# A change to a kernel

A Trainium2 kernel in raw Bass. Each change is traced through the code before it is run; then its result is given, and at the end why.

## The inputs

From the reference program:

~~~python
D_MODEL = 1024
BATCH = 1
SEQ = 256
DEPTH = 1
PLE_DIM = 256
HEAD_DIM = 64
FOX_HEADS = 8
RWKV_HEADS = 8
FOX_WIDTH = FOX_HEADS * HEAD_DIM
RWKV_WIDTH = RWKV_HEADS * HEAD_DIM
MIX_WIDTH = FOX_WIDTH + RWKV_WIDTH
Q_BLOCK = 128
DECAY_LORA = 64
ICLR_LORA = 64
GATE_LORA = 128
FOX_IN = 4 * FOX_WIDTH + FOX_HEADS
RWKV_IN = 3 * RWKV_WIDTH + DECAY_LORA + ICLR_LORA + GATE_LORA
IN_WIDTH = FOX_IN + RWKV_IN
FOX_SPLIT_IDX = (FOX_WIDTH, 2 * FOX_WIDTH, 3 * FOX_WIDTH, 4 * FOX_WIDTH)
RWKV_SPLIT_IDX = (RWKV_WIDTH, 2 * RWKV_WIDTH, 3 * RWKV_WIDTH,
                  3 * RWKV_WIDTH + DECAY_LORA, 3 * RWKV_WIDTH + DECAY_LORA + ICLR_LORA)
N_EXPERTS = 32
TOP_K = 4
EXPERT_FF = 1024
SWIGLU_LIMIT = 7.0
SWIGLU_ALPHA = 1.702
MOE_BLOCK = 256
NORM_EPS = 1e-6
GN_EPS = 64e-5
kernel_name = "fox_rwkv7_hybrid_moe_ple_block"
~~~

The reference program's inputs, by name, type and shape:

~~~text
x: float32 [1, 256, 1024]
p: float32 [1, 1, 256, 256]
mix_norm: float32 [1, 1024]
w_in: float32 [1, 1024, 3848]
fox_f_bias: float32 [1, 8]
fox_q_norm: float32 [1, 64]
fox_k_norm: float32 [1, 64]
rwkv_mu: float32 [1, 1792]
rwkv_w0: float32 [1, 512]
rwkv_w2: float32 [1, 64, 512]
rwkv_a0: float32 [1, 512]
rwkv_a2: float32 [1, 64, 512]
rwkv_g2: float32 [1, 128, 512]
rwkv_k_k: float32 [1, 512]
rwkv_k_a: float32 [1, 512]
rwkv_r_k: float32 [1, 8, 64]
rwkv_ln_w: float32 [1, 512]
rwkv_ln_b: float32 [1, 512]
w_out: float32 [1, 1024, 1024]
moe_norm: float32 [1, 1024]
w_router: float32 [1, 1024, 32]
b_router: float32 [1, 32]
w_gu: float32 [1, 32, 1024, 2048]
b_gu: float32 [1, 32, 2048]
w_down: float32 [1, 32, 1024, 1024]
b_down: float32 [1, 32, 1024]
ple_norm: float32 [1, 1024]
w_ple_gate: float32 [1, 1024, 1024]
w_ple_proj: float32 [1, 256, 1024]
final_norm: float32 [1024]
~~~

## The kernel

This version passes the check below. Parts that the changes do not touch are left out, as marked.

~~~python
from contextlib import ExitStack
import concourse.bass as bass
from concourse import mybir
F32 = mybir.dt.float32
F16 = mybir.dt.float16
I32 = mybir.dt.int32
ALU = mybir.AluOpType
ACT = mybir.ActivationFunctionType
AX = mybir.AxisListType
P = 128
D = 1024
SEQ = 256
TB = SEQ // P
KD = D // P
PLE = 256
HD = 64
NHEAD = 8
NJ = NHEAD * HD // P
# ... lines 19 to 29 left out
SLOTS = 64
NCH = SEQ // SLOTS
NITEM = NE + SEQ * TOPK // SLOTS
IW = NITEM + 1
NSLOT = 6
PW = 512
FAR = 1000.0
PLACE = (8, 9, 0, 1, 2, 10, 3, 6, 11, 7, 4, 5, 12, 13, 14)
NEXTRA = 3
NHALF = 7
PAD = -3.0e38
FOXW, RW0 = NHEAD * HD, 4 * NHEAD * HD + NHEAD
ZP = [(RW0 + 3 * FOXW, 256), (RW0 + FOXW, PW), (RW0, PW), (RW0 + 2 * FOXW, PW),
      (0, PW), (FOXW, PW), (3 * FOXW, PW), (2 * FOXW, PW)]
Z_PIECE = [0] * 2 + [1] * 4 + [2] * 4 + [3] * 4 + [4] * 4 + [5] * 4 + [6] * 4
NZ = len(Z_PIECE)
N_SHIFT = 14
Z_DONE = [2, 6, 10, 14, 18, 22, 26, NZ + 3]
def layout(spec):
    at, out = 0, {}
    for name, n in spec:
        out[name] = (at, at + n)
        at += n
    return out, at
CONST, NCONST = layout([("blk", P), ("inclT", CH), ("strictT", CH), ("m0", CH)]
                       + [(f"m{k}T", CH) for k in range(6)]
                       + [("eye", CH), ("causal", P), ("reset", SEQ), ("tri", P), ("ones", SEQ),
                          ("iota_s", 2 * SLOTS), ("delta", NHEAD), ("iota_i", IW), ("thr", 1), ("fold", NE), ("fold8", NHEAD), ("eval", P),
                          ("far", P)])
PARAM, NPARAM = layout([("mix", KD), ("moe", KD), ("ple", KD), ("mu", N_SHIFT), ("w0", NJ), ("a0", NJ), ("k_k", NJ),
                        ("k_a", NJ), ("r_k", NJ), ("ln_w", NJ), ("ln_b", NJ), ("qn", 1), ("kn", 1), ("fb", 1), ("ident", P)])
# ... lines 61 to 68 stand in the diff
MIX_ORDER += [("x", 0), ("sc", 0), ("u", 0), ("sc", 1), ("d", 0), ("zh", 28), ("z", 28), ("y", 0)]
for _c in range(1, NC):
    MIX_ORDER += [("x", _c), ("pt", _c - 1), ("u", _c), ("o", _c - 1)] + [("sc", _c + 1), ("d", _c)] * (_c < NC - 1) + [("y", _c)]
MIX_ORDER += [("pt", NPAIR - 1), ("o", NPAIR - 1)]
PE_STEPS = ([f"hT{k}" for k in range(KD)] + ["z0", "z1"] + [f"z{n}" for n in range(2, 7)] + ["uwua"]
            + [f"z{n}" for n in range(7, 10)] + ["g", "ssk"] + [f"z{n}" for n in range(10, 18)] + ["bn"])
PE_STEPS += [f"{kind}{n}" for kind, n in MIX_ORDER if kind not in ASIDE]
PE_STEPS += ["var", "xo00", "xo01", "T00", "xo10", "T01", "xo11", "T10", "lt0", "T11", "lg0", "lt1", "lg1", "rank", "pp0", "pp2",
             "rrT", "grT", "count", "pos", "ri", "gi", "ei"]
ON_VECTOR = {"ma": ["at"], "aa": ["aa", "mq1", "cen"], "qsq": ["qsq"], "ffa": ["ffabs"], "fc": ["fc"],
             "qn": ["qn", "ksqf"], "kn": ["kn"]}
ON_SCALAR = {"qss": ["qln"], "kss": ["kln"], "qexp": ["qrs"], "kexp": ["krs"],
             "ff": ["ffh"], "ffe": ["ffe", "ffl"], "fg": ["fg"]}
mixv, mixa = [], []
for kind, n in MIX_ORDER:
    mixv += ON_VECTOR.get(kind, [])
    mixa += ON_SCALAR.get(kind, [])
    if kind == "z":
        mixa += [f"z{n}"]
    elif kind == "q":
        mixv += [f"mq{n + 1}"] * (n < 5) + {3: ["mks"], 5: ["mki"]}.get(n, [])
        mixa += [f"q{n}"] + {1: ["kp"], 2: ["vp"], 4: ["bp"]}.get(n, [])
    elif kind in ("t", "tt"):
        mixv += [f"t{n}"] * (kind == "t") + [f"tt{n}"]
    elif kind == "sc":
        mixv += [f"mx{n}"]
        mixa += [f"p{n}"]
    elif kind == "pt":
        mixv += [f"pr{n}"]
        mixa += [f"pt{n}"]
    elif kind == "o":
# ... lines 100 to 104 left out
    elif kind in ("x", "y"):
        mixa += [f"{kind}{n}"]
DVE_STEPS = (["init", "hn0", "hn1"] + [f"hT{k}" for k in range(0, KD, 2)]
# ... lines 108 to 111 left out
ACT_STEPS = (["ssq0", "rstd0", "ssq1", "rstd1"] + [f"hT{k}" for k in range(1, KD, 2)]
# ... lines 113 to 115 left out
def fox_rwkv7_moe_ple(nc, t, out):
    with ExitStack() as ctx:
# ... lines 118 to 121 left out
        PS = ctx.enter_context(nc.psum_tensor("PS", [P, 8, 512], F32))
        PSF = PS[:, :, :].rearrange("p b n -> p (b n)")
        ring = sb("ring", [P, NSLOT, KD * PW])
        con = sb("con", [P, NCONST])
        prm = sb("prm", [P, NPARAM])
        xq = sb("xq", [P, TB * D])
        hT = sb("hT", [P, KD, SEQ])
        B = sb("B", [P, 15, D])
# ... lines 130 to 134 left out
        wff = sb("wff", [P, KD, NHEAD])
        wr = sb("wr", [P, KD, NE])
        brt = sb("brt", [P, NE])
        S = sb("S", [P, 2, NJ * HD])
# ... lines 139 to 163 left out
        def bank(b, w=512):
            return PS[:, b, 0:w]
        def banks16(b):
            return PSF[:, b * 512:b * 512 + 1024].rearrange("p (g c) -> p g c", g=16)
        def two(b):
            return PSF[:, b * 512:b * 512 + 1024]
        xs = xq[:, :].rearrange("p (b d) -> p b d", b=TB)
        QT = xq[:, 0:D].rearrange("p (j t) -> p j t", j=NJ)
        KT = xq[:, D:2 * D].rearrange("p (j t) -> p j t", j=NJ)
        scale_x = [B[:, PLACE[b], 0:P] for b in range(TB)]
        AR = B[:, PLACE[10]:PLACE[10] + 2, :].rearrange("p a n -> p (a n)").rearrange("p (g s c) -> p g s c", g=16, s=2)
        rzf = rz[:, :, :].rearrange("p a b -> p (a b)")[:, 0:1024]
        att = [a[:, 0:768].rearrange("p (h n) -> p h n", h=2) for a in (rzf, lora)]
        attT = flat(1)[:, 0:768]
        mixT = hT
        PP = B[:, 12, :].rearrange("p (b n) -> p b n", b=TB)
        extra = [B[:, 4 * a:4 * a + 4, :].rearrange("p a n -> p (a n)") for a in range(NEXTRA)]
        h2T = B[:, 12:14, :].rearrange("p a n -> p (a n)").rearrange("p (k t) -> p k t", k=KD)
        wgate = ring[:, 3:5, :]
        gfin = ring[:, 5, 0:D]
        gate, junk = ring[:, 0, 0:2 * D], ring[:, 1, :]
        wproj0 = hT[:, :, :].rearrange("p a b -> p (a b)")[:, 0:2 * PW].rearrange("p (k n) -> p k n", k=2)
        wproj1 = B[:, 13, 0:PW], B[:, 13, PW:2 * PW]
        centre = XU[:, 0, 0:CH]
        pTt = XU[:, :, :].rearrange("p a n -> p (a n)").rearrange("p (k t) -> p k t", k=2)
        ht2 = hT[:, :, :].rearrange("p a b -> p (a b)")
        dead = CONST["blk"][0]
        bdn = con[:, dead:dead + PW]
        early = (B[:, 13, 0:PW], B[:, 13, PW:2 * PW], LZ[:, :, :].rearrange("p a b -> p (a b)"),
                 con[:, dead + PW:dead + 2 * PW], FG[:, 2:4, :].rearrange("p a b -> p (a b)"), stash[:, 8 * PW:9 * PW])
        kept = stash[:, 0:8 * PW]
        NEARLY, KEPT_ITEM = len(early), 17
        e_g, e_s, e_l, e_act = (ht2[:, 512 * a:512 * a + 512] for a in range(4))
        fv2 = FV[:, :, :].rearrange("p a b -> p (a b)")
# ... lines 198 to 204 stand in the diff
        GTs = rzf[:, 512:768]
        LT = [rzf[:, 512 + b * P:512 + (b + 1) * P] for b in range(TB)]
        OHB = rzf[:, 768:768 + SLOTS]
        ysb = B[:, 14, 0:512]
        Xg = B[:, 14, 512:1024]
        LG = S[:, 1, 0:72].rearrange("p (b e) -> p b e", b=TB)
        LGR = S[:, 1, 72:144].rearrange("p (b e) -> p b e", b=TB)
        TOP = S[:, 1, 144:160].rearrange("p (b n) -> p b n", b=TB)
        CK = LZ[:, :, :].rearrange("p a b -> p (a b)")[:, 0:3 * P]
        SCORES = (6, 0, 6, 0)
        STATE_X, STATE_U, STATE_D, STATE_Y = (4 * 512 + SEQ * n for n in (0, 1, 0, 2))
        R = S[:, 0, :].rearrange("p (s e) -> p s e", e=NE)
        RR = aT.rearrange("p (s e) -> p s e", e=NE)
        RRT, GRT = lora[:, 0:SEQ], lora[:, SEQ:2 * SEQ]
        SEL4 = lora[:, 2 * SEQ:3 * SEQ].rearrange("p (b n) -> p b n", b=TB)
        OH = lora[:, 768:768 + IW]
        EF = lora[:, 848:848 + IW]
        s_x = [sem(f"x{b}_landed") for b in range(TB)]
        s_prm = sem("parameters_landed")
        s_in = sem("constants_landed")
        s_aux = sem("small_weights_landed")
        s_slot = [sem(f"slot{i}_landed") for i in range(NSLOT)]
        s_bd = sem("b_down_landed")
        s_x2 = sem("x_again_landed")
        s_bt = sem("expert_bias_landed")
        s_we = [sem(f"expert_piece{q}_landed") for q in range(6)]
        s_odd = [sem(f"odd_expert_piece{q}_landed") for q in range(3, 6)]
        s_early = sem("kept_item_first_rows_landed")
        s_kept = sem("kept_item_second_piece_landed")
        s_ple = sem("layer_projection_landed")
# ... lines 235 to 238 left out
        s_dve = sem("vector_steps_done")
        s_act = sem("scalar_steps_done")
# ... lines 241 to 253 left out
        s_glu = sem("glu_clamped")
        s_sig = sem("glu_sigmoid_done")
        s_eact = sem("expert_activation_done")
        s_atp = sem("activation_transposed")
        s_aT = sem("transposed_activation_in_sbuf")
        s_ysb = sem("expert_output_in_sbuf")
        s_scat = sem("expert_output_added")
        s_tpe = sem("tail_tensor_steps_done")
        s_tdve = sem("tail_vector_steps_done")
        s_tact = sem("tail_scalar_steps_done")
        s_out = sem("output_stored")
        def value(names):
            return {n: i + 1 for i, n in enumerate(names)}
        pe_at = value(PE_STEPS)
        dve_at, act_at = value(DVE_STEPS), value(ACT_STEPS)
        TPE_STEPS = ["s0", "s1", "pl1", "t00", "t01", "t10", "gate0", "t11", "gate1", "gate2", "gate3", "gate4"]
        TDVE_STEPS = ["x300", "x301", "hT00", "x310", "x311", "hT10", "half0", "half1",
                      "gp0", "x40", "gp1", "x41", "part0", "out00", "out01", "gp2", "x42", "gp3", "x43", "gain10", "sum1", "part1",
                      "gp4", "x44", "sq4", "out11"]
        TACT_STEPS = ["hT01", "sq00", "sq01", "ln0", "rstd0", "hT11", "sq10", "sq11", "ln1", "rstd1", "gate0", "sq0",
                      "gate1", "sq1", "lnA", "rstdA", "gate2", "sq2", "gate3", "sq3", "gate4", "lnB", "rstdB", "out10"]
        tpe_at, tdve_at, tact_at = value(TPE_STEPS), value(TDVE_STEPS), value(TACT_STEPS)
        tables = {"dve": (DVE_STEPS, s_dve), "act": (ACT_STEPS, s_act), "pe": (PE_STEPS, s_pe),
                  "tdve": (TDVE_STEPS, s_tdve), "tact": (TACT_STEPS, s_tact), "tpe": (TPE_STEPS, s_tpe)}
        done = dict.fromkeys(tables, 0)
        def finish(ins, who, name):
            names, s = tables[who]
            assert names[done[who]] == name, (who, names[done[who]], name)
            done[who] += 1
            ins.then_inc(s, 1)
        block = ctx.enter_context(nc.Block())
# ... lines 285 to 296 stand in the diff
                    sp.dma_start(lora[:, :], t["lora"]).then_inc(s_aux, 16)
                    sp.dma_start(wff[:, :, :], t["wff"].rearrange("p (k n) -> p k n", k=KD)).then_inc(s_aux, 16)
                    sp.dma_start(wr[:, :, :], t["wr"].rearrange("p (k n) -> p k n", k=KD)).then_inc(s_aux, 16)
                    sp.dma_start(brt[:, :], t["brt"]).then_inc(s_aux, 16)
            def first_item(q):
                sp.dma_start(ring[:, q, :], t["we"][0, q]).then_inc(s_we[q], 16)
            def after(n):
                sp.wait_ge(s_pe, pe_at[f"z{n}"])
            after(1)
            piece(6, t["wz6"], PW)
            after(5)
            piece(7, t["wz7"], PW)
            after(9)
            first_item(2)
            after(13)
            first_item(3)
            sp.dma_start(kept, t["we"][KEPT_ITEM, 1]).then_inc(s_kept, 16)
            after(17)
            sp.dma_start(ring[:, 4, :], t["wo"][0]).then_inc(s_slot[4], 16)
            after(21)
            sp.dma_start(ring[:, 5, :], t["wo"][1]).then_inc(s_slot[5], 16)
            after(23)
            first_item(0)
            after(NZ + 2)
            first_item(1)
            sp.wait_ge(s_pe, pe_at[f"sc{NPAIR - 1}"])
            sp.dma_start(xq[:, :], t["x"]).then_inc(s_x2, 16)
            sp.wait_ge(s_pe, pe_at[f"y{NC - 1}"])
            for a in range(2):
                sp.dma_start(extra[a], t["we"][1, 3 + a]).then_inc(s_odd[a], 16)
            sp.wait_ge(s_dve, dve_at[f"o{NPAIR - 1}"])
# ... lines 328 to 339 left out
            sp.dma_start(extra[2], t["we"][1, 5]).then_inc(s_odd[2], 16)
# ... lines 341 to 346 left out
            def place(q, odd):
                return extra[q - 3] if odd and q >= 3 else ring[:, q, :]
            def landed(q, odd):
                return s_odd[q - 3] if odd and q >= 3 else s_we[q]
            half = KD * PW // 2
# ... lines 352 to 393 left out
            in_turn(2 * EARLY + 2, False, range(3))
            in_turn(2 * EARLY + 3, True)
            with sp.Fori(EARLY, KEPT_ITEM // 2 - 2) as p:
                in_turn(2 * p + 4, False)
                in_turn(2 * p + 5, True)
            in_turn(KEPT_ITEM - 1, False)
            in_turn(KEPT_ITEM, True, kept_item=True)
            sp.wait_ge(s_used, 6 * KEPT_ITEM + 1)
            for k in range(2):
                sp.dma_start(wproj1[k], t["wproj"][1, :, k * PW:(k + 1) * PW]).then_inc(s_ple1, 16)
            with sp.Fori(KEPT_ITEM // 2 - 1, pairs) as p:
                in_turn(2 * p + 4, False)
                in_turn(2 * p + 5, True)
            for q in range(2):
                sp.wait_ge(s_used, 12 * last_pair + (q + 4))
                sp.dma_start(wgate[:, q, :], t["wgate"][q]).then_inc(s_gate[q], 16)
            sp.wait_ge(s_used, 12 * last_pair + 6)
            sp.dma_start(gfin, t["gfin"]).then_inc(s_gf, 16)
            def store(b, q):
                sp.dma_start(out[:, b, q * PW:(q + 1) * PW], xs[:, b, q * PW:(q + 1) * PW]).then_inc(s_out, 16)
            sp.wait_ge(s_tdve, tdve_at["out00"])
            store(0, 0)
            sp.wait_ge(s_tdve, tdve_at["out01"])
            store(0, 1)
            sp.wait_ge(s_tact, tact_at["out10"])
            store(1, 0)
            sp.wait_ge(s_tdve, tdve_at["out11"])
            store(1, 1)
            sp.wait_ge(s_out, 16 * 4)
        @block.tensor
        def _(pe):
# ... lines 425 to 430 stand in the diff
                pe.wait_ge(s_dve, dve_at[f"hn{b}"])
                for k in range(KD):
# ... lines 433 to 443 stand in the diff
                        pe.wait_ge(s_act, act_at["kln"])
                    elif n > NZ:
                        pe.wait_ge(s_act, act_at["kln"])
                        pe.wait_ge(s_act, act_at[f"z{NZ - 3}"])
                piece = Z_PIECE[n] if n < NZ else 7
                first = n >= NZ or n == 0 or Z_PIECE[n - 1] != piece
                if first and n != NZ:
                    pe.wait_ge(s_slot[piece % NSLOT], 16 * (piece // NSLOT + 1))
                if n == NZ:
                    pe.wait_ge(s_aux, 64)
                width = ZP[piece][1]
                w = ring[:, piece % NSLOT, 0:KD * width].rearrange("p (k c) -> p k c", k=KD)
# ... lines 456 to 461 stand in the diff
                        rows = slice(NE * (k % 4), NE * (k % 4) + NE)
                        four = wff[:, k // 4 * 4:k // 4 * 4 + 4, :].rearrange("p k n -> p (k n)")
                        mm = pe.matmul(PS[rows, z_bank(n), 0:SEQ], four, hT[:, k, :], start=(k < 4), stop=(k >= 4))
                    else:
                        b = n - NZ - 1
                        mm = pe.matmul(bank(z_bank(n)), hT[:, k, b * P:(b + 1) * P], w[:, k, :], **flags)
                if 1 in halves:
                    fin(mm, f"z{n}")
            def sums(b0, src, name):
                for j in range(NJ):
                    mm = pe.matmul(PS[:, b0 + j // 2, (j % 2) * SEQ:(j % 2 + 1) * SEQ], blk, src[:, j, :],
                                   start=True, stop=True)
                fin(mm, name)
            for n in range(7):
                z(n)
            pe.wait_ge(s_act, act_at["lz"])
            pe.wait_ge(s_aux, 64)
            for j in range(NJ):
                cols = slice((j % 2) * SEQ, (j % 2 + 1) * SEQ)
                pe.matmul(PS[:, 4 + j // 2, cols], lora[0:64, j * P:(j + 1) * P], LZ[0:64, 0, :], start=True, stop=True)
                mm = pe.matmul(PS[:, 6 + j // 2, cols], lora[64:P, j * P:(j + 1) * P], LZ[64:P, 0, :],
                               start=True, stop=True)
            fin(mm, "uwua")
            for n in range(7, 10):
                z(n)
            pe.wait_ge(s_act, act_at["swaa"])
            for j in range(NJ):
                mm = pe.matmul(PS[:, 4 + j // 2, (j % 2) * SEQ:(j % 2 + 1) * SEQ],
                               lora[:, FOXW + j * P:FOXW + (j + 1) * P], LZ[:, 1, :], start=True, stop=True)
            fin(mm, "g")
# ... lines 492 to 512 left out
            pe.wait_ge(s_act, act_at["nk"])
            sums(6, b4(7), "bn")
            def columns(i, k, bit):
                return lambda rows, g: level_half(i, k, bit)[rows, g]
            def ar(s):
                return lambda rows, g: AR[rows, g, s, :]
            def masked(rows, g):
                return lora[rows, g * CH:(g + 1) * CH]
            def matrices(kind):
                if kind == "ma":
                    pe.wait_ge(s_act, act_at["g"])
                    pe.wait_ge(s_dve, dve_at["tildes"])
                    fin(per_head((4, blocks(4), ar(0), 1), (6, blocks(4), ar(1), 0)), "ma0")
                elif kind == "aa":
                    pe.wait_ge(s_dve, dve_at["at"])
                    fin(per_head((4, ar(0), blocks(4), 1), (6, blocks(4), ar(0), 0)), "aa0")
                elif kind == "ff":
                    pe.wait_ge(s_act, act_at[f"z{NZ}"])
                    fin(pe.matmul(PS[0:NHEAD, z_bank(NZ), SEQ:2 * SEQ], c_("fold8"), ff4, start=True, stop=True), "ff0")
                elif kind == "qss":
                    pe.wait_ge(s_dve, dve_at["qsq"])
                    pe.wait_ge(s_act, act_at["z21"])
                    sums(0, rzf.rearrange("p (j t) -> p j t", j=NJ), "qss0")
                elif kind == "kss":
                    pe.wait_ge(s_dve, dve_at["ksqf"])
                    pe.wait_ge(s_dve, dve_at["mks"])
                    sums(2, rzf.rearrange("p (j t) -> p j t", j=NJ), "kss0")
            def level(kind, k):
                if kind == "q":
                    pe.wait_ge(s_dve, dve_at[f"mq{k}"])
                    if k > 1:
                        pe.wait_ge(s_dve, dve_at[f"tt{k - 1}"])
                    beside = ()
                    if k == 1:
# ... lines 547 to 552 stand in the diff
                        pe.wait_ge(s_act, act_at["vp"])
                        beside = ((2, blocks(1), ar(0), 0),)
                    elif k == 4:
                        pe.wait_ge(s_act, act_at["kp"])
                        pe.wait_ge(s_dve, dve_at["tt3"])
                        beside = ((4, blocks(4), eye, 0),)
                    elif k == 5:
                        pe.wait_ge(s_act, act_at[f"z{NZ - 1}"])
                        beside = ((0, blocks(1), ar(1), 0),)
                    fin(per_head((6, masked, blocks(8), 1), *beside), f"q{k}")
                elif kind == "t":
                    pe.wait_ge(s_act, act_at[f"q{k}"])
                    fin(per_head((6, blocks(14), columns(q_at(k), k, 0), 1), (7, blocks(q_at(k)), columns(14, k, 1), 0), n=CH // 2), f"t{k}")
                else:
                    pe.wait_ge(s_act, act_at[f"q{k}"])
                    fin(per_head((7, blocks(q_at(k)), columns(14, k, 1), 0), n=CH // 2), f"tt{k}")
            def heads(kind, j):
                both = [(2 * j + h2, slice(64 * h2, 64 * h2 + 64)) for h2 in range(2)]
                if kind == "sc":
                    b0 = SCORES[j]
                    if j == 0:
                        pe.wait_ge(s_dve, dve_at["fc"])
                        pe.wait_ge(s_dve, dve_at["kn"])
                        pe.wait_ge(s_act, act_at["q5"])
                    elif j == 1:
                        pe.wait_ge(s_dve, dve_at["mki"])
                    for h2, (h, rows) in enumerate(both):
                        r = slice(rows.start, rows.start + 8)
                        a = CONST["delta"][0] + h
                        pe.matmul(PS[:, b0 + h2, 0:3 * P], con[r, a:a + 1].to_broadcast([8, P]), CK[r, :],
                                  start=True, stop=False, skip_group_check=True)
# ... lines 584 to 588 left out
                elif kind == "pt":
                    pe.wait_ge(s_dve, dve_at[f"pr{j}"])
                    if j == 0:
                        pe.wait_ge(s_act, act_at[f"z{NZ + 1}"])
                        pe.wait_ge(s_act, act_at[f"z{NZ + 2}"])
# ... lines 594 to 599 left out
                else:
                    pe.wait_ge(s_act, act_at[f"pt{j}"])
# ... lines 602 to 607 left out
            def state(kind, c):
# ... lines 609 to 623 left out
                if kind == "x":
                    if c == 0:
                        pe.wait_ge(s_dve, dve_at[f"tt{max(LEVELS)}"])
                        pe.wait_ge(s_act, act_at["bp"])
                    else:
                        pe.wait_ge(s_dve, dve_at[f"s{c - 1}"])
                    mm = both(STATE_X, [(ar_(0), of(S, c % 2)), (blk_(2), blk_(3))])
                elif kind == "u":
                    pe.wait_ge(s_act, act_at[f"x{c}"])
# ... lines 633 to 636 left out
                else:
                    pe.wait_ge(s_dve, dve_at[f"u{c}"])
                    if c:
                        pe.wait_ge(s_act, act_at[f"y{c - 1}"])
                    mm = both(STATE_Y, [(of(S, c % 2), ar_(1)), (of(XU, 1), blk_(12)), (blk_(3), blk_(13))])
                fin(mm, f"{kind}{c}")
            for kind, n in MIX_ORDER:
                if kind == "zh":
                    z(n, halves=(0,))
                elif kind == "z":
                    z(n, halves=(1,) if ("zh", n) in MIX_ORDER else (0, 1))
# ... lines 648 to 655 left out
            def w_out(b, q, ks):
                w = ring[:, 4 + q, :].rearrange("p (k c) -> p k c", k=KD)
                for k in ks:
                    mm = pe.matmul(bank(2 * q + b), mixT[:, k, b * P:(b + 1) * P], w[:, k, :],
                                   start=(k == 0), stop=(k == KD - 1))
                return mm
            fox, rwkv = range(NJ), range(NJ, KD)
            pe.wait_ge(s_dve, dve_at[f"o{NPAIR - 1}"])
            pe.wait_ge(s_slot[4], 32)
            w_out(0, 0, fox)
            pe.wait_ge(s_dve, dve_at["vsq"])
            sums(6, b4(1), "var")
            pe.wait_ge(s_slot[5], 32)
            w_out(0, 1, fox)
            w_out(1, 0, fox)
            w_out(1, 1, fox)
            def x_transposes(b, q):
                pe.wait_ge(s_dve, dve_at[f"xo{b}{q}"])
                for k in range(4):
                    a = (4 * q + k) * P
                    mm = pe.transpose(PS[:, 4 + 2 * b + q, k * P:(k + 1) * P], xs[:, b, a:a + P], ident)
                fin(mm, f"T{b}{q}")
            def logits(b, ks):
                for k in ks:
                    rows = slice(NE * (k % 4), NE * (k % 4) + NE)
                    mm = pe.matmul(PS[rows, b, 0:P], wr[:, k, :], h2T[:, k, b * P:(b + 1) * P], start=(k < 4), stop=(k >= 4))
                return mm
            def folded(b):
                pe.wait_ge(s_dve, dve_at[f"lt{b}"])
                fin(pe.matmul(PS[:, b, P:P + NE], LT[b], c_("fold"), start=True, stop=True), f"lg{b}")
            pe.wait_ge(s_dve, dve_at["mix"])
            fin(w_out(0, 0, rwkv), "xo00")
            fin(w_out(0, 1, rwkv), "xo01")
            x_transposes(0, 0)
            fin(w_out(1, 0, rwkv), "xo10")
            x_transposes(0, 1)
            fin(w_out(1, 1, rwkv), "xo11")
# ... lines 693 to 705 stand in the diff
                if k == 1:
                    fin(mm, f"pp{2 * b}")
            def project_late(b, k):
                mm = pe.matmul(bank(6 + b), pTt[:, k, b * P:(b + 1) * P], wproj1[k], start=(k == 0), stop=(k == 1))
                if b == 1 and k == 1:
                    finish(mm, "tpe", "pl1")
            pe.wait_ge(s_dve, dve_at["sel0"])
            pe.matmul(PS[:, 4, 0:NE], c_("tri"), R[:, 2, :], start=True, stop=True)
            pe.matmul(PS[:, 4, NE:2 * NE], c_("ones")[:, 0:P], R[:, 2, :], start=True, stop=False)
            pe.wait_ge(s_ple, 32)
            project(0, 0)
            pe.wait_ge(s_dve, dve_at["sel1"])
            fin(pe.matmul(PS[:, 4, NE:2 * NE], c_("tri"), R[:, 3, :], start=False, stop=True), "rank")
            project(0, 1)
            def rows4(i):
                return RR[:, i:i + 4, :].rearrange("p a b -> p (a b)")
            def overflow_rows():
                pe.wait_ge(s_act, act_at["pp2"])
                pe.wait_ge(s_dve, dve_at["rr"])
                for b in range(TB):
                    mm = pe.transpose(PS[:, 2, b * P:(b + 1) * P], rows4(4 * b), ident)
                fin(mm, "rrT")
                for b in range(TB):
                    mm = pe.transpose(PS[:, 3, b * P:(b + 1) * P], rows4(8 + 4 * b), ident)
                fin(mm, "grT")
                for b in range(TB):
                    mm = pe.matmul(PS[:, 5, 0:1], SEL4[:, b, :], c_("ones")[:, 0:1], start=(b == 0), stop=(b == 1))
                fin(mm, "count")
            def overflow_places():
                pe.wait_ge(s_dve, dve_at["valid"])
                fin(pe.matmul(PS[:, 0, 0:1], c_("tri"), col[:, 20:21], start=True, stop=True), "pos")
            def overflow_tables():
                pe.wait_ge(s_dve, dve_at["oh"])
                pe.wait_ge(s_act, act_at["grT"])
# ... lines 740 to 754 left out
            def gather(n):
                pe.wait_ge(s_sel, n)
                for b in range(TB):
                    for h in range(2):
                        mm = pe.matmul(PS[64 * h:64 * h + 64, 6, :], PM[:, b, :], xs[:, b, 512 * h:512 * h + 512],
# ... lines 760 to 780 left out
            def product(i, odd, q, bank_, lhs, first, kept_item=False, behind=False, halved=False, front=None):
                weights = extra[q - 3] if odd and q >= 3 else ring[:, q, :]
# ... lines 783 to 794 left out
                elif odd:
                    pe.wait_ge(s_odd[q - 3], 8 * i + 8)
# ... lines 797 to 889 left out
            def last_transposes(b, q):
                pe.wait_ge(s_tdve, tdve_at[f"x3{b}{q}"])
                for k in range(4):
                    a = (4 * q + k) * P
                    mm = pe.transpose(PS[:, 4 + q, k * P:(k + 1) * P], xs[:, b, a:a + P], ident)
                finish(mm, "tpe", f"t{b}{q}")
            def gates(b, q, ks, c0=0, c1=PW):
                w = wgate[:, q, :].rearrange("p (k c) -> p k c", k=KD)
                for k in ks:
                    mm = pe.matmul(PS[:, 2 * q + b if c0 == 0 else 4, 0:c1 - c0], hT[:, k, b * P:(b + 1) * P], w[:, k, c0:c1],
                                   start=(k == 0), stop=(k == KD - 1))
# ... lines 901 to 911 left out
            finish(gates(0, 1, range(KD)), "tpe", "gate1")
            pe.wait_ge(s_tdve, tdve_at["hT10"])
            pe.wait_ge(s_tact, tact_at["hT11"])
            finish(gates(1, 0, range(KD)), "tpe", "gate2")
            finish(gates(1, 1, range(KD), 0, 256), "tpe", "gate3")
            finish(gates(1, 1, range(KD), 256, 512), "tpe", "gate4")
        @block.scalar
        def _(act):
# ... lines 920 to 929 left out
            act.wait_ge(s_dve, dve_at["init"])
            def inverse_root(dst, ss, bias):
                link(act.activation(dst, ss, ACT.Ln, bias=bias, scale=1.0 / D))
                return act.activation(dst, dst, ACT.Exp, scale=-0.5)
            act.preload_act_table_set("natural_log_exp_and_others")
            for b in range(TB):
                act.wait_ge(s_x[b], 16)
                fin(act.activation(hT[:, 4 * b:4 * b + 4, :].rearrange("p a b -> p (a b)"), xs[:, b, :], ACT.Square,
                                   accum_out=col[:, b:b + 1]), f"ssq{b}")
                act.wait_ge(s_act, act_at[f"ssq{b}"])
                fin(inverse_root(col[:, 4 + b:5 + b], col[:, b:b + 1], eps), f"rstd{b}")
            act.preload_act_table_set("sigmoid_and_others")
            act.wait_ge(s_prm, 16)
            for k in range(1, KD, 2):
                pe_done(f"hT{k}")
                fin(act.activation(hT[:, k, :], bank(k, SEQ), ACT.Copy, scale=p_("mix", k)), f"hT{k}")
            def z(n):
# ... lines 947 to 955 left out
                elif n < NZ:
                    fin(act.activation(FG[:, n - 22, :], bank(n % 4, SEQ), ACT.Copy), f"z{n}")
                elif n == NZ:
                    fin(act.activation(ff4, bank(z_bank(n), SEQ), ACT.Copy), f"z{n}")
                else:
                    act.wait_ge(s_dve, dve_at["fc"])
                    fin(act.activation(FV[:, n - NZ - 1, :], bank(z_bank(n)), ACT.Copy, scale=0.5), f"z{n}")
# ... lines 963 to 966 left out
            fin(act.activation(LZ[:, 1, :], LZ[:, 1, :], ACT.Sigmoid), "lz")
            z(6)
            pe_done("uwua")
            for j in range(NJ):
                cols = slice((j % 2) * SEQ, (j % 2 + 1) * SEQ)
                act.activation(b4(3)[:, j, :], PS[:, 4 + j // 2, cols], ACT.Sigmoid, bias=p_("w0", j))
                ins = act.activation(b4(4)[:, j, :], PS[:, 6 + j // 2, cols], ACT.Sigmoid, bias=p_("a0", j))
            fin(ins, "swaa")
            for n in range(7, 10):
                z(n)
            act.wait_ge(s_dve, dve_at["kmax"])
            link(act.activation(flat(7), flat(7), ACT.Ln, scale=2.0 ** 30))
            fin(act.activation(flat(7), flat(7), ACT.Exp, scale=-0.5, bias=epsc[:, 2:3]), "nk")
            act.wait_ge(s_dve, dve_at["scan"])
            act.activation(flat(3), flat(3), ACT.Exp, scale=-DECAY)
            act.activation(flat(9), flat(8), ACT.Exp, scale=-DECAY)
            fin(act.activation(flat(8), flat(8), ACT.Exp, scale=DECAY), "exps")
            pe_done("g")
            fin(act.activation(flat(5), two(4), ACT.Copy), "g")
            for n in range(10, 18):
                z(n)
            def rsqrt(dst, src, eps_col):
                link(act.activation(dst, src, ACT.Ln, bias=eps_col, scale=1.0 / HD))
                return act.activation(dst, dst, ACT.Exp, scale=-0.5)
            for kind, n in MIX_ORDER:
                if kind == "z":
                    z(n)
                elif kind == "ff":
                    pe_done("ff0")
                    fin(act.activation(tmp8[:, 0, :], PS[0:NHEAD, z_bank(NZ), SEQ:2 * SEQ], ACT.Identity,
# ... lines 997 to 1014 stand in the diff
                    pe_done(f"q{n}")
                    fin(act.activation(flat(q_at(n)), two(6), ACT.Copy), f"q{n}")
                    if n == 1:
                        fin(act.activation(flat(7), two(4), ACT.Copy), "kp")
                    elif n == 2:
                        fin(act.activation(flat(3), two(2), ACT.Copy), "vp")
                    elif n == 4:
                        fin(act.activation(flat(6), two(4), ACT.Copy), "bp")
                elif kind == "sc":
                    act.wait_ge(s_dve, dve_at[f"mx{n}"])
                    b0, m = SCORES[n], 16 * (n % 2)
                    for h2 in range(2):
                        act.activation(att[n % 2][:, h2, 0:P], PS[:, b0 + h2, 0:P], ACT.Exp,
                                       bias=col[:, m + h2:m + h2 + 1], accum_out=col[:, m + 4 + h2:m + 5 + h2])
                        ins = act.activation(att[n % 2][:, h2, P:3 * P], PS[:, b0 + h2, P:3 * P], ACT.Exp,
                                             bias=col[:, m + 2 + h2:m + 3 + h2], accum_out=col[:, m + 6 + h2:m + 7 + h2])
                    fin(ins, f"p{n}")
                elif kind == "pt":
                    pe_done(f"pt{n}")
                    if n:
                        pe_done(f"o{n - 1}")
                    fin(act.activation(attT, PSF[:, 1024:1024 + 6 * P], ACT.Copy), f"pt{n}")
                elif kind == "x":
                    pe_done(f"x{n}")
                    fin(act.activation(XU[:, 0, :], PSF[:, STATE_X:STATE_X + SEQ], ACT.Copy), f"x{n}")
                elif kind == "y":
                    pe_done(f"y{n}")
                    fin(act.activation(b4(8)[:, :, n * CH:(n + 1) * CH],
                                       PSF[:, STATE_Y:STATE_Y + SEQ].rearrange("p (j t) -> p j t", j=NJ), ACT.Copy), f"y{n}")
            act.preload_act_table_set("natural_log_exp_and_others")
            pe_done("var")
            fin(rsqrt(flat(1), two(6), epsc[:, 1:2]), "gsd")
            def squares_x(b, q):
                act.wait_ge(s_dve, dve_at[f"xo{b}{q}"])
                spare = (ysb, Xg, xT, rzf[:, 0:512])[2 * b + q]
                fin(act.activation(spare, xs[:, b, 512 * q:512 * q + 512],
# ... lines 1051 to 1055 left out
            def rms(b):
                act.wait_ge(s_dve, dve_at[f"half{b}"])
                act.wait_ge(s_act, act_at[f"sq{b}1"])
# ... lines 1059 to 1078 left out
            act.wait_ge(s_act, act_at["pp0"])
# ... lines 1080 to 1103 left out
            def transposed(b):
                act.wait_ge(s_tpe, tpe_at[f"t{b}1"])
                for k in range(4, KD):
                    ins = act.activation(hT[:, k, b * P:(b + 1) * P], PS[:, 5, (k - 4) * P:(k - 3) * P], ACT.Copy,
                                         scale=p_("ple", k))
                fin_t(ins, f"hT{b}1")
                for q in range(2):
                    act.wait_ge(s_tdve, tdve_at[f"x3{b}{q}"])
                    square(f"sq{b}{q}", 2 * b + q, xs[:, b, q * PW:(q + 1) * PW], PW * (2 * b + q))
            def root(name, dst, ss, bias):
                fin_t(act.activation(dst, ss, ACT.Ln, bias=bias, scale=1.0 / D), f"ln{name}")
                act.wait_ge(s_tact, tact_at[f"ln{name}"])
                fin_t(act.activation(dst, dst, ACT.Exp, scale=-0.5), f"rstd{name}")
            def gated(g, b, c0, c1, bank_, at):
                act.wait_ge(s_tpe, tpe_at[f"gate{g}"])
                fin_t(act.activation(gate[:, b * D + c0:b * D + c1], PS[:, bank_, at:at + c1 - c0],
                                     ACT.Sigmoid, scale=col[:, 4 + b:5 + b]), f"gate{g}")
            def squared(g, b, c0, c1):
                act.wait_ge(s_tdve, tdve_at[f"x4{g}"])
                square(f"sq{g}", 20 + g, xs[:, b, c0:c1], 4 * PW + (PW * g if g < 3 else 3 * PW))
            transposed(0)
            act.preload_act_table_set("natural_log_exp_and_others")
# ... lines 1126 to 1132 left out
            act.preload_act_table_set("sigmoid_and_others")
# ... lines 1134 to 1138 left out
            act.preload_act_table_set("natural_log_exp_and_others")
# ... lines 1140 to 1142 left out
            act.preload_act_table_set("sigmoid_and_others")
# ... lines 1144 to 1148 left out
            act.preload_act_table_set("natural_log_exp_and_others")
# ... lines 1150 to 1153 left out
            fin_t(act.activation(xs[:, 1, 0:PW], xs[:, 1, 0:PW], ACT.Copy, scale=col[:, 15:16]), "out10")
        @block.vector
        def _(v):
# ... lines 1157 to 1166 left out
            def act_done(name):
                v.wait_ge(s_act, act_at[name])
# ... lines 1169 to 1176 left out
            fin(v.memset(S[:, :, :], 0.0), "init")
# ... lines 1178 to 1181 left out
            for k in range(0, KD, 2):
                pe_done(f"hT{k}")
                fin(v.tensor_scalar(hT[:, k, :], bank(k, SEQ), p_("mix", k), None, ALU.mult), f"hT{k}")
# ... lines 1185 to 1231 left out
            def normalise(off, name, scale, step):
                link(tt(xq[:, off:off + D], xq[:, off:off + D], rzf, ALU.mult))
                fin(v.tensor_scalar(xq[:, off:off + D], xq[:, off:off + D], p_(name), scale, ALU.mult, ALU.mult), step)
# ... lines 1235 to 1241 left out
            for kind, n in MIX_ORDER:
                if kind == "ffa":
# ... lines 1244 to 1247 left out
                elif kind == "qsq":
                    act_done("z17")
                    fin(tt(rzf, xq[:, 0:D], xq[:, 0:D], ALU.mult), "qsq")
                elif kind == "fc":
# ... lines 1252 to 1255 left out
                    fin(v.tensor_copy(CK[64:72, :], CK[0:8, :]), "fc")
                elif kind == "qn":
                    act_done("qrs")
                    normalise(0, "qn", HD ** -0.5, "qn")
                    fin(tt(rzf, xq[:, D:2 * D], xq[:, D:2 * D], ALU.mult), "ksqf")
                elif kind == "kn":
                    act_done("krs")
                    normalise(D, "kn", 1.0, "kn")
                elif kind == "ma":
# ... lines 1265 to 1267 left out
                elif kind == "aa":
# ... lines 1269 to 1272 left out
                    fin(tt(b16(14), b16(14), bc("eye"), ALU.add), "aa")
# ... lines 1274 to 1311 left out
                elif kind == "d":
# ... lines 1313 to 1315 left out
                    link(tt(S[:, (n + 1) % 2, :], PSF[:, STATE_D:STATE_D + SEQ], S[:, n % 2, :], ALU.add))
                    nxt = S[:, (n + 1) % 2, :].rearrange("p (j n) -> p j n", j=NJ)
# ... lines 1318 to 1321 left out
            fin(tt(wr[:, :, :], wr[:, :, :], prm[:, a:a + KD].unsqueeze(2).to_broadcast([P, KD, NE]), ALU.mult), "wr")
# ... lines 1323 to 1333 left out
            def add_mix(b, q):
                pe_done(f"xo{b}{q}")
                dst = xs[:, b, q * 512:(q + 1) * 512]
# ... lines 1337 to 1341 left out
            def half_mean(b):
                act_done(f"sq{b}0")
                fin(v.tensor_scalar(col[:, 6 + b:7 + b], col[:, 2 * b:2 * b + 1], 1.0 / D, EPS, ALU.mult, ALU.add), f"half{b}")
# ... lines 1345 to 1379 left out
            def gathered_turned(n):
                a = PARAM["moe"][0]
                v.wait_ge(s_xtp, n)
                tt(xT.rearrange("p (c h s) -> p c h s", c=4, h=2), bank(6).rearrange("p (c h s) -> p c h s", c=4, h=2),
                   prm[:, a:a + KD].rearrange("p (h c) -> p c h", h=2).unsqueeze(3).to_broadcast([P, 4, 2, SLOTS]),
# ... lines 1385 to 1473 left out
            def add_experts(b, q):
                v.wait_ge(s_tpe, tpe_at[f"s{b}"])
                dst = xs[:, b, q * PW:(q + 1) * PW]
                fin_t(tt(dst, bank(2 * q + b), dst, ALU.add), f"x3{b}{q}")
            def last_turned(b):
                v.wait_ge(s_tpe, tpe_at[f"t{b}0"])
                a = PARAM["ple"][0]
                fin_t(tt(hT[:, 0:4, b * P:(b + 1) * P], bank(4).rearrange("p (k t) -> p k t", k=4),
                         prm[:, a:a + 4].unsqueeze(2).to_broadcast([P, 4, P]), ALU.mult), f"hT{b}0")
# ... lines 1483 to 1488 left out
            for b in range(TB):
                v.wait_ge(s_tact, tact_at[f"sq{b}0"])
                fin_t(v.tensor_scalar(col[:, 12 + b:13 + b], col[:, 2 * b:2 * b + 1], 1.0 / D, EPS, ALU.mult, ALU.add), f"half{b}")
            def gated(g, b, c0, c1):
                sig = gate[:, b * D + c0:b * D + c1]
# ... lines 1494 to 1497 left out
                fin_t(tt(xs[:, b, c0:c1], xs[:, b, c0:c1], sig, ALU.add), f"x4{g}")
            def apply_gain(b, q, name):
                dst = xs[:, b, q * PW:(q + 1) * PW]
                fin_t(tt(dst, dst, gfin[:, q * PW:(q + 1) * PW], ALU.mult), name)
            def scaled(b, q, name):
                dst = xs[:, b, q * PW:(q + 1) * PW]
# ... lines 1504 to 1508 left out
            fin_t(v.tensor_scalar(col[:, 18:19], col[:, 20:21], 1.0 / D, EPS, ALU.mult, ALU.add), "part0")
# ... lines 1510 to 1519 left out
            fin_t(v.tensor_scalar(col[:, 19:20], col[:, 19:20], 1.0 / D, EPS, ALU.mult, ALU.add), "part1")
            gated(4, 1, 768, 1024)
            last = xs[:, 1, 768:1024]
# ... lines 1523 to 1554 left out
def kernel(**inputs):
# ... lines 1556 to 1589 left out
    dn = a["w_down"][0].reshape(NE, 2, 4, P, D).transpose(0, 1, 3, 2, 4).reshape(NE, 2, P, 4 * D)
# ... lines 1591 to 1600 left out
    out = nc.dram_tensor("out_0", (SEQ, D), F32, kind="ExternalOutput").ap()
    fox_rwkv7_moe_ple(nc, t, out.rearrange("(b p) d -> p b d", p=P))
    r = run(nc, [arrays], core_ids=[0])
    return r.results[0]["out_0"].reshape(1, SEQ, D)
~~~

## The check

Each version is built for the chip and then run in the instruction-level simulator with its race detector on. The run must end, and the outputs must be finite and agree with the reference within bounds. A version can fail by a data race, a semaphore race, a deadlock, NaN or inf, wrong values, a read of memory that it has not written, or a refusal by the build. The simulator fills memory that was never written with NaN and refuses most reads of bytes that still belong to an earlier tile.

## Change 1, to the kernel above

~~~diff
--- before.py
+++ after.py
@@ -61,8 +61,8 @@
 NPAIR = NHEAD // 2
 LEVELS = range(1, 6)
 ASIDE = ("zh", "qsq", "ffa", "fc", "qn", "kn", "ffe", "qexp", "kexp", "fg")
-MIX_ORDER = [("z", 18), ("z", 19), ("ma", 0), ("z", 20), ("aa", 0), ("z", 21), ("z", 22),
-             ("q", 1), ("z", 26), ("qsq", 0), ("t", 1), ("ff", 0), ("ffa", 0), ("ffe", 0), ("qss", 0), ("fc", 0),
+MIX_ORDER = [("z", 18), ("z", 19), ("ma", 0), ("z", 20), ("aa", 0), ("z", 21), ("z", 26), ("zh", 22),
+             ("q", 1), ("ff", 0), ("qsq", 0), ("z", 22), ("ffa", 0), ("ffe", 0), ("t", 1), ("qss", 0), ("fc", 0),
              ("q", 2), ("qexp", 0), ("zh", 24), ("t", 2), ("qn", 0), ("z", 24), ("q", 3), ("zh", 25), ("t", 3), ("z", 25),
              ("q", 4), ("kss", 0), ("kexp", 0), ("t", 4), ("kn", 0), ("zh", 23), ("q", 5), ("z", 23), ("fg", 0), ("tt", 5),
              ("zh", 27), ("z", 27)]
@@ -198,7 +198,7 @@
         tmp8 = fv2[0:8, 0:768].rearrange("p (s t) -> p s t", s=3)
         ff4 = fv2[:, 768:1024]
         def z_bank(n):
-            return 2 if n == NZ + 2 else n % 4
+            return 3 if n == NZ else 2 if n == NZ + 2 else n % 4
         xT, aT = fv2[:, 0:512], fv2[:, 512:1024]
         PM = rzf[:, 0:TB * SLOTS].rearrange("p (b t) -> p b t", b=TB)
         PG = rzf[:, 128:128 + 2 * TB * SLOTS].rearrange("p (b t) -> p b t", b=TB)
@@ -285,12 +285,13 @@
         @block.sync
         def _(sp):
             sp.dma_start(xs[:, 0, :], t["x"][:, 0:D]).then_inc(s_x[0], 16)
+            sp.dma_start(xs[:, 1, :], t["x"][:, D:2 * D]).then_inc(s_x[1], 16)
             sp.dma_start(prm[:, :], t["prm"]).then_inc(s_prm, 16)
-            sp.dma_start(xs[:, 1, :], t["x"][:, D:2 * D]).then_inc(s_x[1], 16)
             def piece(n, src, cols):
                 sp.dma_start(ring[:, n % NSLOT, 0:KD * cols], src).then_inc(s_slot[n % NSLOT], 16)
-            sp.wait_ge(s_x[0], 16)
             for n in range(NSLOT):
+                if n < TB:
+                    sp.wait_ge(s_x[n], 16)
                 piece(n, t[f"wz{n}"], ZP[n][1])
                 if n == 1:
                     sp.dma_start(con[:, :], t["con"]).then_inc(s_in, 16)
@@ -425,6 +426,9 @@
             def fin(mm, name):
                 finish(mm, "pe", name)
             blk = c_("blk")
+            pe.wait_ge(s_dve, dve_at["init"])
+            for _ in range(12):
+                pe.matmul(PS[:, 7, 0:P], S[:, 0, 0:P], S[:, 1, 0:P], start=True, stop=True)
             pe.wait_ge(s_prm, 16)
             for b in range(TB):
                 pe.wait_ge(s_x[b], 16)
@@ -433,11 +437,9 @@
                     mm = pe.matmul(PS[:, k, b * P:(b + 1) * P], xs[:, b, k * P:(k + 1) * P], scale_x[b], start=True, stop=True)
                     if b == TB - 1:
                         fin(mm, f"hT{k}")
-            pe.wait_ge(s_act, act_at[f"hT{KD - 1}"])
-            pe.wait_ge(s_dve, dve_at[f"hT{KD - 2}"])
             def z(n, halves=(0, 1)):
                 if n >= 4 and 0 in halves:
-                    pe.wait_ge(s_act, act_at[f"z{n - 4}"])
+                    pe.wait_ge(s_act, act_at[f"z{NZ - 7 if n == NZ else n - 4}"])
                     if n in (NZ - 2, NZ - 1):
                         pe.wait_ge(s_act, act_at["qln"])
                     elif n == NZ - 3:
@@ -456,6 +458,10 @@
                 at = (n - Z_PIECE.index(piece)) * P if n < NZ else 0
                 for k in range(4 * halves[0], 4 * halves[-1] + 4):
                     flags = dict(start=(k == 0), stop=(k == KD - 1))
+                    if n == 0 and k % 2:
+                        pe.wait_ge(s_act, act_at[f"hT{k}"])
+                    elif n == 0:
+                        pe.wait_ge(s_dve, dve_at[f"hT{k}"])
                     if n < NZ:
                         mm = pe.matmul(bank(z_bank(n), SEQ), w[:, k, at:at + P], hT[:, k, :], **flags)
                     elif n == NZ:
@@ -547,6 +553,7 @@
                         beside = ((4, blocks(1), eye, 0),)
                     elif k == 2:
                         pe.wait_ge(s_act, act_at["ffh"])
+                        pe.wait_ge(s_act, act_at["z22"])
                         pe.wait_ge(s_dve, dve_at["cen"])
                         beside = ((2, blocks(2), centred, 0),)
                     elif k == 3:
@@ -693,13 +700,14 @@
             x_transposes(1, 0)
             pe.wait_ge(s_dve, dve_at["T01"])
             fin(logits(0, range(KD)), "lt0")
-            pe.wait_ge(s_odd[0], 16)
             x_transposes(1, 1)
             folded(0)
             pe.wait_ge(s_act, act_at["T10"])
             logits(1, fox)
             pe.wait_ge(s_act, act_at["T11"])
             fin(logits(1, rwkv), "lt1")
+            pe.wait_ge(s_odd[0], 16)
+            pe.matmul(PS[:, 5, 0:SEQ], extra[0][:, 0:P], extra[0][:, 0:SEQ], start=True, stop=True)
             folded(1)
             def project(b, k):
                 mm = pe.matmul(bank(2 + b), pTt[:, k, b * P:(b + 1) * P], wproj0[:, k, :], start=(k == 0), stop=(k == 1))
@@ -997,18 +1005,18 @@
                                        bias=p_("fb")[0:NHEAD, :]), "ffh")
                 elif kind == "ffe":
                     act.wait_ge(s_dve, dve_at["ffabs"])
-                    act.preload_act_table_set("exp_and_others")
+                    act.preload_act_table_set("natural_log_exp_and_others")
                     fin(act.activation(tmp8[:, 1, :], tmp8[:, 1, :], ACT.Exp, scale=-1.0), "ffe")
                     act.wait_ge(s_act, act_at["ffe"])
                     fin(act.activation(tmp8[:, 1, :], tmp8[:, 1, :], ACT.Ln, bias=1.0), "ffl")
                 elif kind == "fg":
+                    act.preload_act_table_set("exp_and_others")
                     act.wait_ge(s_act, act_at[f"z{NZ - 3}"])
                     fin(act.activation(FG[:, :, :], FG[:, :, :], ACT.Tanh, scale=0.5), "fg")
                 elif kind in ("qss", "kss"):
                     pe_done(f"{kind}0")
                     fin(act.activation(rzf, two(0 if kind == "qss" else 2), ACT.Ln, bias=eps, scale=1.0 / HD), f"{kind[0]}ln")
                 elif kind in ("qexp", "kexp"):
-                    act.preload_act_table_set("exp_and_others")
                     act.wait_ge(s_act, act_at[f"{kind[0]}ln"])
                     fin(act.activation(rzf, rzf, ACT.Exp, scale=-0.5), f"{kind[0]}rs")
                 elif kind == "q":
~~~

### Trace

1. The hunks, in order.
 - `MIX_ORDER`: `("z",26)` moves to just after z21. z22 is split into `zh` and `z` around q1, ff and qsq. ff, ffa and ffe move ahead of t1.
 - `z_bank`: z26 (NZ = 26) moves from bank 2 to bank 3.
 - Sync queue: x block 1 goes before `prm`; waits on `s_x[0]` and `s_x[1]` precede pieces 0 and 1.
 - Tensor queue: 12 matmuls of `S` into bank 7 after `init`.
 - The two waits for all of hT are dropped, and z0 gets a wait per k. z26 now waits for act z19.
 - q2 gains a wait for act z22.
 - The `s_odd[0]` wait moves later, followed by a matmul of `extra[0]` into bank 5.
 - Scalar queue: `natural_log_exp_and_others` at ffe, `exp_and_others` at fg, and no load at qexp or kexp.

2. Step tables. `Z_PIECE` has 2 + 6·4 = 26 entries, so NZ = 26. The new tensor order is z21, z26, (zh22), q1, ff0, z22, t1, qss0, q2. `zh` is in `ASIDE`, so z22 gets one name, and `if 1 in halves: fin(...)` fires only in the second half. On Scalar the list gives z21, z26, q1, kp, ffh, z22, ffe, ffl, qln, which is what the loop emits. On Vector it gives mq2, qsq, ffabs, t1, tt1, fc. The tables and loops are built from the same `MIX_ORDER`, so `finish` finds its names.

3. Can this order deadlock? q1 on Tensor needs `mq1`, made by aa before it. ff0 needs act z26, and Scalar needs only pe z26, already issued. ffh needs pe ff0. ffabs sits before Vector's t1; its input ffh follows act q1 and kp, which need only pe q1. ffe waits for ffabs, behind mq2 and qsq, and qsq needs z17. q2 needs mq2, tt1, ffh, z22 and cen. Act z22 precedes ffe and needs pe z22, issued before t1. No printed edge returns. The bodies of ffa and the start of fc are left out.

4. Bank 3 for z26. Its previous owner is z19 (19 % 4 = 3), and the wait is now `z{NZ - 7}` = act z19, Scalar's evacuation of that bank. The eight matmuls use columns 0:256 in row groups, k < 4 starting and k ≥ 4 adding. ff0 then writes `PS[0:NHEAD, z_bank(NZ), SEQ:2*SEQ]`, columns 256:512 of bank 3, after `act_at[f"z{NZ}"]`. The Trainium skill's PSUM page says `first_mm` clears bits and not data over bank × quadrant, and z26's sums are complete and already copied. Both Scalar reads use `z_bank(NZ)`.

5. Who writes bank 3 next? q2's `beside` is `(2, blocks(2), centred, 0)`, evacuated through `two(2)`, so it covers banks 2 and 3. Bank 3 needs ffh, waited for. Bank 2 now holds z22, evacuated late, and the added wait for z22 covers it. vp then reads both banks and q3 waits for vp. z23 waits for kln, later still; z27 waits for z23 and z28 for z24, kln and z23.

6. Open group z22 in bank 2. zh22 runs k = 0..3 with start at k = 0, after act z18. Between the halves q1 writes banks 6, 7, 4, 5 and ff0 writes bank 3. Nothing starts a group in bank 2, so bits and partial sums survive. Both halves wait for `s_slot[0]` at 32, piece 6. The reload of slot 0 by `first_item(0)` waits for pe z23; pe order is 22, 24, 25, 23, so it stays behind every reader.

7. Could qss0 meet unread banks 0 and 1? `sums(0, ...)` waits for qsq and act z21; act z20 is earlier. t1 writes banks 6 and 7 after act q1, with no wait removed there. z26's write of `ff4` happens earlier now. Earlier users of FV, if any, are in lines left out; the printed lines name only tmp8 and ff4 there at this stage, so nothing shown collides.

8. z0 without the block wait. k even waits for Vector's `hT{k}`, k odd for Scalar's. k = 0: bank 0 was read by Vector's hT0, so z0 may start there, and hT[:,0,:] is written. k = 3: the Scalar wait hT3. k = 7: Scalar's hT7, the last. Meanwhile engines read banks 1 to 7 while z0 writes bank 0: no shared bank. z1 takes bank 1 after all eight waits, and so do z2 and z3. z4 onwards waits for act z{n-4}.

9. Warm-up matmuls. `S` is [128, 2, 256]; operands `S[:, 0, 0:P]` and `S[:, 1, 0:P]` are fp32 in SBUF and `memset(S[:, :, :], 0.0)` carries `init`, which is waited for. Output is 128 columns of bank 7. hT7's transposing matmuls overwrite bank 7 later on the same engine; the Trainium skill says matmuls complete in program order. Later S writes by Vector in step d follow pe steps long after these. No reader sees the zeros.

10. Sync queue. x0, x1 and prm use separate semaphores. Waiting for `s_x[0]` before piece 0 and `s_x[1]` before piece 1 depends on DMAs already issued. Consumers still wait on `s_x[b]` and `s_prm`. No count changes: each is still 16.

11. The bank 5 matmul. `extra[0]` is B[:, 0:4] flat, 4096 wide; slices 0:128 and 0:256 fit. Its bytes come from `t["we"][1, 3]`, and the wait for 16 on `s_odd[0]` is the full increment. Bank 5 last held T01 (4 + 0 + 1), and `pe.wait_ge(s_dve, dve_at["T01"])` stands before logits(0). The next printed writer is `count`, start=(b == 0), same engine. Does moving the wait uncover a reader? x_transposes(1,1), folded(0) and logits(1) read xs, LT, wr and h2T (B 12:14), none in B[0:4]. The first odd product comes later. Some reloads of extra[0] lie in `in_turn`, whose body is left out; the printed later use, in `product`, gates on `s_odd[q - 3]`.

12. Tables. With `natural_log_exp_and_others` from ffe: Exp, Ln, then qln, qrs, kln and krs, all in that set per the Trainium skill's ScalarE page, with Copy as filler. Tanh at fg gets `exp_and_others`, which lists it. After fg come Copy and the Exp of `sc`; the next Ln is gsd, after its own preload. Could fg land before kexp? The order is kexp, then kn, q5, z23, fg. It does not. ffh uses Identity, filler.

13. Weighing. The riskiest new access is q2's write over banks 2 and 3 with z22 and ff0 both moved there; the added wait for act z22 beside the one for ffh closes it. The earlier ff4 write rests partly on unseen lines but nothing printed contradicts it. The forecast is a pass.

Verdict before the run: it passes the check (chance of passing: 86 in 100).

### Result

The version passed the check.

## Why change 1 passed

A near version failed with a data race:

~~~text
PsumBankConflict: PSUM bank conflict (core 0): PE WRITE(PS) and the earlier Activation READ(PS) both use PSUM bank 2, partitions 0-31, and nothing orders them: the earlier instruction is Activation instruction #53 and engine PE is only synchronized with Activation instructions through #52.
Prior Instruction I-3774 : ACT Activation wait:S[tensor_steps_done]>=40 out=[dt.float32@FG_set:[[1024, 128], [1, 256]]] in=[dt.float32@PS_set+1024:[[4096, 128], [1, 256]], 0, 1, 0] func=ActivationFunctionType.Copy  update:S[scalar_steps_done]++1
[cut]
~~~

From that version to this one:

~~~diff
--- before.py
+++ after.py
@@ -554,4 +554,5 @@
                     elif k == 2:
                         pe.wait_ge(s_act, act_at["ffh"])
+                        pe.wait_ge(s_act, act_at["z22"])
                         pe.wait_ge(s_dve, dve_at["cen"])
                         beside = ((2, blocks(2), centred, 0),)
~~~

The easiest place to break is PSUM bank 2 at q2. Its `beside = ((2, blocks(2), centred, 0),)` fills two banks, 2 and 3, later read back through `two(2)`. Bank 2 holds z22 until Scalar copies it to `FG[:, n - 22, :]`. The new `MIX_ORDER` puts z22 after ff0, so Scalar finishes ffh before z22, and `pe.wait_ge(s_act, act_at["ffh"])` no longer covers that copy. `pe.wait_ge(s_act, act_at["z22"])` does.

The near version lacks exactly this line. Its message names an Activation Copy from PS+1024, which is bank 2, to the start of FG, after tensor step 40. Counting `PE_STEPS` gives z22 as step 40, so the reader is z22's copy. Tensor was synchronized with Scalar only one instruction short of it, which fits ffh. The message cuts off the writing instruction; q2 is the likely one.

In the kernel before the change, z22 came before q1 and z26 waited for act z22, so ff0 and ffh followed the copy.

Bank 3 is safe as well: z26 waits for act z19, ff0 uses the upper 256 columns after act z26, and ffh gates q2. The deciding rule, from the message, is that two engines' accesses to one bank and partitions must be ordered. The Trainium skill's PSUM page says the same by bank and quadrant.

The trace in hindsight. The forecast was right. Step 5 decided it: it found that q2's product covers banks 2 and 3, that z22 is "evacuated late", and that the added wait covers bank 2. The near version's failure confirms that this line is needed. Recounted, every step's conclusion holds, with slips of wording. Step 8's "z4 onwards waits for act z{n-4}" leaves out z26, which waits for act z19 as steps 1 and 4 say. Step 13's "both moved there" fits only ff0: z22 was in bank 2 before the change too (22 % 4 = 2), and only its place in the order moved. Steps 3, 7 and 11 rested partly on left-out lines, among them the body of ffa and the start of fc, earlier users of FV, and the body of `in_turn`. The pass settles for the simulator the doubts about deadlock, about the earlier write of `ff4`, and about the reload of `extra[0]`. The activation table sets of step 12 rest on the skill page; their behaviour on the chip was not run.

To carry over. When a reordering moves one PSUM bank's evacuation behind the step whose completion a later writer waits for, recount that engine's step order and check that the writer waits for the last reader of every bank it covers, here both banks of a two-bank product.
